# A change to a kernel

A Trainium2 kernel in raw Bass. Each change is traced through the code before it is run; then its result is given, and at the end why.

## The inputs

From the reference program:

~~~python
D_MODEL = 1024
BATCH = 1
SEQ = 256
DEPTH = 2
HEAD_DIM = 128
MOBA_HEADS = 4
RET_HEADS = 4
MOBA_BLOCK = 256
MOBA_TOPK = 3
MOBA_QCHUNK = 32
RET_CHUNK = 128
CONV_WIDTH = 3
PEER_HEADS = 8
PEER_NKEYS = 128
PEER_NEXPERTS = PEER_NKEYS * PEER_NKEYS
PEER_TOPK = 16
PEER_DKEY = 256
PEER_TOKCHUNK = 128
ROPE_THETA = 10000.0
EPS = 1e-6
N_EVEN = (DEPTH + 1) // 2
N_ODD = DEPTH // 2
MOBA_W = MOBA_HEADS * HEAD_DIM
RET_W = RET_HEADS * HEAD_DIM
EVEN_SPLITS = (MOBA_W, MOBA_W, MOBA_W, RET_W, RET_W, RET_W, RET_W)
EVEN_IN = sum(EVEN_SPLITS)
EVEN_OUT_IN = MOBA_W + RET_W
DEPTH_2 = 1
N_META = 16
BLOCK = 128
PAD_FRONT = BLOCK - N_META
HEAD_DIM_2 = 64
FOX_HEADS = 8
SWA_Q_HEADS = 8
SWA_KV_HEADS = 2
WINDOW = 128
N_BUCKETS = 32
MAX_DISTANCE = 128
D_FF = 2816
NEG = -1e30
FORGET_BIAS_INIT = 2.0
FOX_W = FOX_HEADS * HEAD_DIM_2
SWA_QW = SWA_Q_HEADS * HEAD_DIM_2
SWA_KVW = SWA_KV_HEADS * HEAD_DIM_2
D_IN = 3 * FOX_W + FOX_HEADS + SWA_QW + 2 * SWA_KVW + 2 * D_MODEL
def setup_inputs(seed=0):
    out = dict(first_inputs(seed))
    for name, value in second_inputs(seed + 1).items():
        if name != "x":
            out[name + "_2"] = value
    return out
def setup_inputs(seed=0):
    import zlib
    import numpy as np
    out = dict(_drawn_inputs(seed))
    spreads = {}
    factors = {'norm_ffn': 4.555,
     'forget_bias_2': 38.912,
     'fox_q_norm_2': 3.734,
     'fox_k_norm_2': 4.102,
     'swa_q_norm_2': 5.887,
     'swa_k_norm_2': 5.759,
     'swa_sinks_2': 8.0}
    for name, (base, spread) in spreads.items():
        noise = np.random.default_rng([zlib.crc32(name.encode()), seed]).standard_normal(out[name].shape)
        drawn = base * np.exp(spread * noise) if base else spread * noise
        out[name] = __import__('jax').numpy.asarray(drawn.astype(out[name].dtype))
    for name, factor in factors.items():
        out[name] = (out[name] * factor).astype(out[name].dtype)
    return out
~~~

## The kernel

This version passes the check below. Parts that the changes do not touch are left out, as marked.

~~~python
from contextlib import ExitStack
import numpy as np
import concourse.bass as bass
from concourse import mybir
ALU = mybir.AluOpType
ACT = mybir.ActivationFunctionType
AX = mybir.AxisListType
F32 = mybir.dt.float32
F32R = mybir.dt.float32r
F16 = mybir.dt.float16
U32 = mybir.dt.uint32
P = 128
D = 1024
K = D // P
S = 256
META = 16
TA = META + S
XS = slice(META, TA)
ALL = slice(0, TA)
# ... lines 20 to 34 left out
FF = 2816
FC = FF // P
FOXH = 8
HD2 = 64
DX = 384
DM = 272
# ... lines 41 to 46 stand in the diff
    ("inner", 0), ("decay", 0), ("inner", 1), ("decay", 1), ("proj", 10),
    ("outer", 0), ("unit", 0), ("outer", 1), ("rot", 10), ("unit", 1), ("scale", 0), ("scale", 1), ("proj", 14),
    ("rot", 14), ("val", 3),
    ("inner", 2), ("decay", 2), ("proj", 11),
    ("outer", 2), ("unit", 2), ("scale", 2), ("rot", 11), ("proj", 15),
# ... lines 52 to 89 left out
COPIES = 32
# ... lines 91 to 100 left out
SEGMENTS = [("up", None, 0, 24), ("upcoef", None, 16, 24), ("down", 0, None, 8), ("pair", 8, 48, 32), ("pair", 40, 80, 24),
# ... lines 102 to 121 left out
SLOTS_OF = {"up": 1, "upcoef": 1, "pair": 2, "down": 1}
# ... lines 123 to 135 left out
W0 = {}
_n = 0
for _name, _count in STAGES:
    W0[_name] = _n
    _n += _count
def plan_slots():
    slots, base = [], {}
    def linear(name, items, kinds, array, first=0):
        base[name] = len(slots)
        n = first
        for i, (kind, j) in enumerate(items):
            if kind in kinds:
                for _ in range(2 if kind == "val" else 1):
                    slots.append((array, n, D, ("item", W0[name] + i)))
                    n += 1
    parts_used = [0]
    def out(name, array, widths):
        base[name] = len(slots)
        for c in range(K):
            for part, width in enumerate(widths):
                used = ("item", W0[name] + c)
                if part < len(widths) - 1:
                    used = ("part", parts_used[0])
# ... lines 159 to 190 left out
SLOTS, SLOT0 = plan_slots()
# ... lines 192 to 195 left out
CONST = {}
# ... lines 197 to 207 left out
        self.sem, self.n = sem, 0
    def up(self):
        self.n += 1
        return 1
def build(nc, a):
    with ExitStack() as ctx:
        def sb(name, shape, dt=F32):
            return ctx.enter_context(nc.sbuf_tensor(name, shape, dt))
        def sem(name):
            return ctx.enter_context(nc.semaphore(name))
# ... lines 218 to 223 stand in the diff
        const = sb("const", [P, N_CONST])
        rstd = sb("rstd", [P, TA])
        lead_gain = sb("lead_gain", [P, 2, K])
        desk = sb("desk", [P, 3 * 2 * (P + 4 * HALF)])
        normed = desk[:, 0:K * TA].rearrange("p (k t) -> p k t", k=K)
        product = sb("product", [P, 2, S])
# ... lines 230 to 238 left out
        square_sum = gate_b.rearrange("p k t -> p (k t)")[:, 0:TA]
        square = gate_b.rearrange("p k t -> p (k t)")[:, TA:3 * TA].rearrange("p (b t) -> p b t", b=2)
        by_token = desk[:, 0:NT * D].rearrange("p (t d) -> p t d", t=NT)
        spare = gate_b.rearrange("p k t -> p (k t)")[:, 3 * TA:3 * TA + S]
        gate2 = [desk[:, 0:K * S].rearrange("p (k t) -> p k t", k=K), gate_b]
# ... lines 244 to 252 stand in the diff
        acc = ctx.enter_context(nc.psum_tensor("acc", [P, 4, 512], F32))
        work = ctx.enter_context(nc.psum_tensor("work", [P, 4, 512], F32))
        def cst(name, rows=P):
            lo, hi = CONST[name]
            return const[0:rows, lo:hi]
        ident, iota = cst("ident"), cst("iota")
        act_gates = cst("causal")[:, 0:S // 4].rearrange("p (j t) -> p j t", t=BLOCK)
        gains = cst("gains").rearrange("p (n k) -> p n k", k=K)
# ... lines 261 to 263 left out
        used = {}
# ... lines 265 to 283 left out
        silu1 = view("even", [HEADS, S])
        scores1 = view("even", [4, S])
        prob1 = view("even", [2, NT, S])
        inner1 = view("even", [2, 384])
        ret1 = view("even", [HEADS, S])
# ... lines 289 to 294 stand in the diff
        u_pad = view("odd", [2, S + 2])
        y_tmp = view("odd", [2, 2, S])
        used["peer"] = HELD * S
# ... lines 298 to 315 left out
        coef = arena[:, HELD * S:].rearrange("p (g t f) -> p g t f", t=S, f=BLOCK)
# ... lines 317 to 322 stand in the diff
        used["lead"] = 16384
        squares = view("lead", [K, TA])
        squares4 = view("lead", [K, S])
        raw7_hi, raw7_lo = [view("lead", [K, S], arena_parts) for _ in range(2)]
        qk2 = view("mix", [QK2, TA])
# ... lines 328 to 353 left out
        mix_y = view("after", [2, S])
        mix_t = view("after", [2, 2, S])
        x_in = [sem("x_in0"), sem("x_in1")]
        early_in, meta_in = sem("early_in"), sem("meta_in")
# ... lines 358 to 363 left out
        squares_ready, plain_ready, lead_ready = sem("squares_ready"), sem("plain_ready"), sem("lead_ready")
# ... lines 365 to 371 left out
        normed_ready, stream_ready = sem("normed_ready"), sem("stream_ready")
        turned_ready = sem("turned_ready")
        first_hi, first_lo, first_square = sem("first_hi"), sem("first_lo"), sem("first_square")
# ... lines 375 to 385 left out
        ff_ready = sem("ff_ready")
# ... lines 387 to 390 left out
        branch_ready, branch_sum, branch_hi = sem("branch_ready"), sem("branch_sum"), sem("branch_hi")
        first_turned, second_turned, back_done = sem("first_turned"), sem("second_turned"), sem("back_done")
        gains_ready, lead_hi, lead_lo, lead_square = sem("gains_ready"), sem("lead_hi"), sem("lead_lo"), sem("lead_square")
        sum_ready, sum_done, root_ready, silu_ready = sem("sum_ready"), sem("sum_done"), sem("root_ready"), sem("silu_ready")
        meta_scaled, square4_ready = sem("meta_scaled"), sem("square4_ready")
# ... lines 396 to 400 left out
        vec = Tally(sem("vec_step"))
# ... lines 402 to 412 left out
        def plain(n, k, cols):
            return gate_b[:, k, :] if n in (1, 3) else normed[:, k, cols]
# ... lines 415 to 440 left out
        def product3(pe, out, n, k, hi, lo, start, stop, **more):
            m = n % RING
            w_hi, w_lo = ring_hi[:, m, k * P:(k + 1) * P], ring_lo[:, m, k * P:(k + 1) * P]
            pe.matmul(out, w_hi, hi, start=start, stop=False, **more)
            pe.matmul(out, w_hi, lo, start=False, stop=False, **more)
            return pe.matmul(out, w_lo, hi, start=False, stop=stop, **more)
# ... lines 447 to 454 left out
        def _(sp):
            def load(n):
                src, width = source(n)
# ... lines 458 to 460 left out
            def expert_loads(l):
                for x, (kind, e, h, steps) in enumerate(SEGMENTS):
                    base, per = SLOT0[f"expert{l}.{x}"], 4 * SLOTS_OF[kind]
# ... lines 464 to 502 left out
        def _(pool):
# ... lines 504 to 542 left out
            pool.dma_start(a["scratch"].rearrange("q h d -> h q d"),
                           table_out[0:FOXH, :].unsqueeze(1).to_broadcast([FOXH, COPIES, DTAB])).then_inc(table_stored, 16)
# ... lines 545 to 550 left out
            for t in range(NT):
                n = P * (t + 1)
                for lo, width, first in ((META, n, 255 - P * t), (0, META, DX + 255 - P * t)):
                    for q in range(0, P, COPIES):
                        src = bass.AP(a["scratch"].tensor, first - q, [[FOXH * DTAB - 1, COPIES], [DTAB, FOXH], [1, width]])
                        pool.dma_start(bias2[q:q + COPIES, t, :, lo:lo + width], src).then_inc(bias_in, 16)
        @block.tensor
        def _(pe):
            def norm(n, cols):
                w = W0[f"norm{n}"]
                wait_bank(pe, w)
# ... lines 562 to 568 stand in the diff
                    pe.wait_ge(lo_ready, n + 1)
                for k in range(K):
                    if ready is not None:
                        pe.wait_ge(ready, k + 1)
                        if k == 0:
                            pe.wait_ge(half_lo, 1)
                        elif k == K // 2:
# ... lines 576 to 582 stand in the diff
                pe.wait_ge(lo_ready, n + 2)
                for k in range(K):
                    pe.wait_ge(ready, count + k + 1)
                    for x in range(2):
                        mm = product3(pe, work[:, (w + x) % 4, 0:width], n + x, k, hi[:, k, cols], lo[:, k, cols], k == 0, k == K - 1)
                        if k == K - 1:
                            mm.then_inc(bank_done[(w + x) % 4], 1)
                    then(k)
            def project_raw(w, n, x, cols):
                project_two(w, n, slice(0, S), raw_ready, K * SUMMED.index(x), *raw_parts[x], lambda k: k == 2 and norm(x, cols))
            def values(w, n, slots, tiles):
                wait_bank(pe, w)
                pe.wait_ge(lo_ready, n + slots)
                m = n % RING
                assert m + slots <= RING
                for t, lo in enumerate(tiles):
# ... lines 599 to 605 stand in the diff
                mm.then_inc(bank_done[w % 4], 1)
            def even():
                n = SLOT0["even"]
                for kind, j in EVEN_ITEMS:
                    w = even_bank(kind, j) if (kind, j) in EVEN_BANKS else None
# ... lines 611 to 623 stand in the diff
                        pe.wait_ge(first_sum, 1)
                        pe.matmul(acc[:, 0, 0:S], cst("inv_d"), squares[:, 0, XS], start=True, stop=True).then_inc(first_done, 1)
# ... lines 626 to 684 left out
            def linear(name, hi, lo, width, ready, blocks=K, first=range(K)):
                n = SLOT0[name]
                for c in range(K):
                    w = W0[name] + c
                    wait_bank(pe, w)
                    for y, k in enumerate([*first, *range(K, blocks)] if c == 0 else range(blocks)):
                        if k % K == 0:
                            pe.wait_ge(lo_ready, n + k // K + 1)
                        if c == 0:
                            pe.wait_ge(*ready(k))
                        mm = product3(pe, work[:, w % 4, 0:width], n + k // K, k % K, hi(k), lo(k), y == 0, y == blocks - 1)
                        if k % K == K - 1 and k < blocks - 1 and blocks > K:
                            mm.then_inc(part_used, 1)
                    mm.then_inc(bank_done[w % 4], 1)
                    n += -(-blocks // K)
            def mix_out():
                n, w0, soon = SLOT0["mixout"], W0["mixout"], K - 3
                order = [(c, k) for ks in (range(soon), range(soon, K)) for c in range(2) for k in ks] + [(c, k) for c in range(2, K) for k in range(K)]
                for c, k in order:
                    w = w0 + c
                    if k == 0:
                        wait_bank(pe, w)
# ... lines 707 to 713 stand in the diff
                n = SLOT0[f"query{l}"]
# ... lines 715 to 737 left out
                def up(n, w, i=0, slots=4, step=1):
# ... lines 739 to 745 stand in the diff
                    pe.wait_ge(lo_ready, i * slots + (n + 1))
# ... lines 747 to 754 left out
                def coefficients(w, count):
                    b = count % 4
                    wait_bank(pe, w)
                    pe.wait_ge(hots_ready, count + 1)
                    if b == 0:
                        pe.wait_ge(act_gated, count // 4 + 1)
# ... lines 761 to 765 left out
                pe.wait_ge(normed_ready, K * (l + 1))
                for x, (kind, e, h, steps) in enumerate(SEGMENTS):
                    w0, base = W0[f"expert{l}.{x}"], SLOT0[f"expert{l}.{x}"]
                    if kind == "upcoef":
                        for q in range(K * BESIDE):
                            u, k = q // K, q % K
                            if k == 0:
# ... lines 773 to 779 stand in the diff
                                c = q // 3
# ... lines 781 to 816 left out
            def sum_squares(l):
                width = TA if l else S
                def add(k):
                    pe.wait_ge(lead_square, l * (K + 1) + k + 1)
                    mm = pe.matmul(acc[:, 0, 0:width], cst("inv_d"), squares[:, k, TA - width:TA], start=(k == 0), stop=(k == K - 1))
                    if k == K - 1:
                        mm.then_inc(sum_done, 1)
                def then(k):
                    if k:
                        add(k - 1)
                    if k == K - 1:
# ... lines 828 to 840 stand in the diff
                    if x == 1 and i == 24:
# ... lines 842 to 851 stand in the diff
                for i, (kind, j) in enumerate(MIX_ITEMS):
                    w = w0 + i
                    cols = XS if j < 4 or 8 <= j < 12 else ALL
                    width = cols.stop - cols.start
                    if kind == "forget":
                        wait_bank(pe, w)
                        for k in range(K):
                            mm = pe.matmul(work[0:FOXH, w % 4, 0:TA], w_forget[:, k, :], normed[:, k, ALL], start=(k == 0), stop=(k == K - 1))
                        mm.then_inc(bank_done[w % 4], 1)
                    elif kind == "proj":
                        if j == 0:
                            project_raw(w, n, 6, ALL)
# ... lines 864 to 879 stand in the diff
                        pe.wait_ge(*freed(w0 + MIX_ITEMS.index(("vproj", j))))
                        for t, (lo, count) in enumerate(((0, P), (P, P), (S, META))):
                            mm = pe.transpose(work[0:count, w % 4, t * P:(t + 1) * P], val2raw[:, j % 2, lo:lo + count], ident)
# ... lines 883 to 889 left out
                    else:
                        pe.wait_ge(const2_in, 16 * 7)
                        wait_bank(pe, w)
                        lo, hi = ((0, DX), (DX, DTAB))[j]
                        pe.matmul(work[0:FOXH, w % 4, 0:hi - lo], table[0:NB + 1, :], onehot[0:NB + 1, lo:hi], start=True, stop=True).then_inc(bank_done[w % 4], 1)
# ... lines 895 to 984 left out
        def _(act):
# ... lines 986 to 990 left out
            def norm(n, cols, beside=lambda k: None):
# ... lines 992 to 996 left out
                act.wait_ge(*done(w))
# ... lines 998 to 1004 stand in the diff
                    split_to(SLOT0[name] + (c + 1) * widths - 1)
            def load_root():
                act.activation(small[:, 6:7], eps_col, ACT.Sqrt)
            def split_and_square(name, n, cols, widths=1):
                width = cols.stop - cols.start
                load_root()
                for c in range(K + 1):
                    if c < K:
                        split_to(SLOT0[name] + (c + 1) * widths - 1)
                    if c:
                        k = c - 1
                        act.wait_ge(*freed(W0[name] + k))
                        act.activation(raw_parts[n][0][:, k, :], stream[:, k, XS], ACT.Copy, scale=gains[:, n, k:k + 1]).then_inc(raw_lead, 1)
                        if k >= 3:
                            act.wait_ge(square_used, (K - 1) * SUMMED.index(n) + k - 2)
                        act.activation(square[:, k % 2, 0:width] if k else square_sum[:, 0:width], stream[:, k, cols], ACT.Square).then_inc(squares_ready, 1)
            def empty(w, dst, src, func=ACT.Copy):
                act.wait_ge(*done(w))
                act.activation(dst, src, func).then_inc(bank_free[w % 4], 1)
            def first_parts():
                load_root()
# ... lines 1026 to 1032 stand in the diff
                        act.wait_ge(landed[0], 16)
                        act.activation(ring_hi[:, 0, D // 2:D], ring[:, 0, D // 2:D], ACT.Copy).then_inc(hi_ready, 1)
                        ahead[0] = 1
                split_to(-1)
                for k in range(K):
                    act.activation(squares[:, k, XS], stream[:, k, XS], ACT.Square).then_inc(first_square, 1)
            def even():
# ... lines 1040 to 1113 left out
            def peer(l):
# ... lines 1115 to 1117 left out
                def first_queries(k):
                    if k == 0:
                        split_to(n + 1)
                    elif k in (3, 4):
                        empty(w + k - 3, query[:, k - 3, :], work[:, (w + k - 3) % 4, 0:S])
# ... lines 1123 to 1131 stand in the diff
                    if kind == "query":
                        if j < 2:
# ... lines 1134 to 1141 left out
                def gate_exp(t):
                    act.wait_ge(*freed(W0[f"query{l}"] + QUERY_ITEMS.index(("rstd", 0))))
                    act.wait_ge(gate_diff_ready, NT * l + t + 1)
                    act.activation(chosen[:, t, 2, :].rearrange("p (k h) -> p h k", h=PH), pair[:, t, :].rearrange("p (h k) -> p h k", k=TOPK), ACT.Exp, scale=small[:, 2 + t:3 + t]).then_inc(gate_exp_ready, 1)
# ... lines 1146 to 1183 left out
                for x, (kind, e, h, steps) in enumerate(SEGMENTS):
# ... lines 1185 to 1190 left out
                    w0, base = W0[f"expert{l}.{x}"], SLOT0[f"expert{l}.{x}"]
# ... lines 1192 to 1238 left out
                    else:
# ... lines 1240 to 1245 stand in the diff
                lead_norm(l)
            def lead_norm(l):
                n, cols = (SLOT0["odd"], XS) if l == 0 else (SLOT0["ffn1"], ALL)
                load_root()
                if l:
                    act.activation(squares[:, :, 0:META], stream[:, :, 0:META], ACT.Square).then_inc(lead_square, 1)
# ... lines 1252 to 1258 stand in the diff
                act.wait_ge(sum_done, l + 1)
                if l:
                    act.activation(rstd[:, 0:META], acc[:, 0, 0:META], ACT.Sqrt, bias=eps_col)
                act.activation(rstd[:, cols.stop - cols.start - S:cols.stop - cols.start], acc[:, 0, cols.stop - cols.start - S:cols.stop - cols.start], ACT.Sqrt,
                               bias=eps_col if l == 0 else eps2_col).then_inc(root_ready, 1)
            def odd():
                for i, (kind, c) in enumerate(ODD_ITEMS):
                    split_to(SLOT0["odd"] + i)
                    if kind == "cgate":
                        w = W0["odd"] + i
                        if c >= 2:
                            act.wait_ge(*freed(W0["odd"] + ODD_ITEMS.index(("value", c - 2))))
# ... lines 1271 to 1364 left out
            def attend():
# ... lines 1366 to 1378 left out
                def turn_copy(w, u, i):
# ... lines 1380 to 1384 left out
                    else:
                        act.wait_ge(*done(w))
                        act.activation(prob2[:, h % 2, 0, t, :], work[:, w % 4, 0:P], ACT.Copy)
                        act.activation(prob2[0:META, h % 2, 1, t, :], work[0:META, w % 4, P:2 * P], ACT.Copy).then_inc(bank_free[w % 4], 1)
# ... lines 1389 to 1392 left out
            def branch():
                split_to(SLOT0["branch"])
# ... lines 1395 to 1401 stand in the diff
            act.wait_ge(memset_done, 3)
            first_parts()
            even()
# ... lines 1405 to 1420 left out
        def _(dve):
# ... lines 1422 to 1424 left out
            def split_to(n):
                while ahead[0] < len(SLOTS) and ahead[0] <= n + AHEAD:
# ... lines 1427 to 1433 stand in the diff
            def norm(n, cols, beside=lambda k: None):
# ... lines 1435 to 1445 left out
                for k in range(K + 1):
                    beside(k)
                    if k < K:
                        dve.scalar_tensor_tensor(plain(n, k, cols), stream[:, k, cols], gains[:, n, k:k + 1], rstd[:, 0:width], ALU.mult, ALU.mult
# ... lines 1450 to 1463 stand in the diff
                            part = slice(first, first + D // 2)
                            dve.wait_ge(ready, n)
                            dve.tensor_tensor(ring_lo[:, 0, part], ring[:, 0, part], ring_hi[:, 0, part].bitcast(F32), ALU.subtract).then_inc(done_sem, 1)
                        ahead[0] = 1
                split_to(-1)
                dve.tensor_tensor(root4, gains[:, 4, :], gains[:, 4, :], ALU.mult).then_inc(gains_ready, 1)
                dve.tensor_tensor(gain45, gains[:, 4, :], gains[:, 5, :], ALU.mult).then_inc(vec.sem, vec.up())
            def even():
# ... lines 1472 to 1590 left out
            def add_square(n, k, cols):
                width = cols.stop - cols.start
                hi, lo = raw_parts[n]
# ... lines 1594 to 1635 left out
            def choose(l):
# ... lines 1637 to 1648 left out
                for t in range(NT):
# ... lines 1650 to 1681 left out
                    for x in range(2):
# ... lines 1683 to 1688 left out
                        dve.tensor_tensor(rank_key.rearrange("p r (k h) -> p r k h", h=PH), rank_hot.rearrange("p r (k h) -> p r k h", h=PH),
                                          best_f[:, t, x, :, :].unsqueeze(2).to_broadcast(shape), ALU.mult).then_inc(vec.sem, vec.up())
# ... lines 1691 to 1705 left out
                    dve.tensor_tensor(gate, gate, psum8[:, t, 0, :].unsqueeze(2).to_broadcast([P, PH, TOPK]), ALU.mult).then_inc(picks_ready, 1)
            def peer(l):
# ... lines 1708 to 1719 stand in the diff
                    dve.wait_ge(*freed(W0[f"turn{l}"] + t))
# ... lines 1721 to 1723 left out
                dve.tensor_tensor(gates16[:, :, 1, :], by_block(gate_rest), gates16[:, :, 0, :], ALU.subtract).then_inc(vec.sem, vec.up())
# ... lines 1725 to 1729 left out
                def one_hots(count, tok, w):
# ... lines 1731 to 1734 left out
                    if b == 0 and count:
                        dve.wait_ge(act_gated, count // 4)
# ... lines 1737 to 1772 left out
                for x, (kind, e, h, steps) in enumerate(SEGMENTS):
                    if x == 0:
                        continue
                    w0, base = W0[f"expert{l}.{x}"], SLOT0[f"expert{l}.{x}"]
# ... lines 1777 to 1795 left out
                    def four(at, i):
                        for j in range(at, at + 4):
                            if e is not None:
                                weigh(e + j, i)
                            for y in range(slots):
# ... lines 1801 to 1809 stand in the diff
                    dve.tensor_copy(by_token[:, 1, half * 512:(half + 1) * 512], acc[:, 2 * half + 1, :]).then_inc(second_turned, 1)
                lead_norm(l)
            def lead_norm(l):
                n, width = (SLOT0["odd"], S) if l == 0 else (SLOT0["ffn1"], TA)
                for k in range(K + 1):
                    if k < K:
                        dve.wait_ge(back_done, l * K + 2 * (k // 2) + 2)
                        dve.tensor_tensor(stream[:, k, XS], stream[:, k, XS], acc[:, k // 2, (k % 2) * S:(k % 2 + 1) * S], ALU.add).then_inc(stream_block, 1)
# ... lines 1818 to 1825 stand in the diff
                split_to(n + 1)
# ... lines 1827 to 1829 left out
                if l == 0:
                    dve.tensor_tensor(spare, rstd[:, 0:S], rstd[:, 0:S], ALU.mult).then_inc(vec.sem, vec.up())
                    step()
            def odd():
# ... lines 1834 to 1865 left out
            def feed_forward(x, cols):
                width = cols.stop - cols.start
                for i, (kind, c) in enumerate(FFN_ITEMS):
                    split_to(SLOT0[f"ffn{x}"] + i)
                    w = W0[f"ffn{x}"] + i
                    if kind == "ffgate":
# ... lines 1872 to 1883 left out
                        elif c > 13:
                            k = c - 14
                            dve.scalar_tensor_tensor(stream[:, k, XS], stream[:, k, XS], gains[:, 4, k:k + 1], spare, ALU.mult, ALU.mult).then_inc(vec.sem, vec.up())
                    else:
                        dve.wait_ge(*done(w))
                        dve.tensor_tensor(ff_hid[:, c % 2, 0:width], work[:, w % 4, 0:width], rstd[:, 0:width], ALU.mult).then_inc(bank_free[w % 4], 1)
                        dve.wait_ge(*freed(w))
# ... lines 1891 to 1897 stand in the diff
                    split_to(n + k - 1)
                if k % 2 == 0 and k < K:
# ... lines 1900 to 1902 left out
                    dve.tensor_tensor(qk2raw[:, j, 0:S], work[:, w % 4, 0:S], rstd[:, XS], ALU.mult).then_inc(bank_free[w % 4], 1)
            def mix():
# ... lines 1905 to 1907 left out
                for i, (kind, j) in enumerate(MIX_ITEMS):
# ... lines 1909 to 1935 left out
                    elif kind == "table":
                        lo, hi = ((0, DX), (DX, DTAB))[j]
# ... lines 1938 to 1941 left out
            def attend():
                def out(w, u):
                    x, h = u // FOXH, u % FOXH
                    half = slice((h % 2) * HD2, (h % 2 + 1) * HD2)
                    src = work[half, w % 4, 0:S]
# ... lines 1947 to 1957 left out
                def beside(u):
                    split_to(SLOT0["gates"] + (u - 1) // 2)
                    if 5 <= u < 5 + SWA_PARTS:
                        whole, highs, lows = swa_part(u - 5)
                        dve.wait_ge(swa_hi, u - 4)
                        for low in lows:
                            ins = dve.tensor_tensor(low, whole, highs[0].bitcast(F32), ALU.subtract)
                        ins.then_inc(swa_lo, 1)
                dve.wait_ge(*freed(W0["mix"] + MIX_ITEMS.index(("turnf", 0))))
                soft_rows(ATT_ITEMS, "att", scores2, HEADS * NT, term, lambda u: META + P * (u % NT + 1), lambda u: u >= FOXH * NT, out,
                          beside)
# ... lines 1969 to 1975 stand in the diff
                    split_to(SLOT0["branch"] + c)
                    dve.wait_ge(gate_ready, 2 * (c // 2) + 2)
                    for x in range(2):
                        dve.wait_ge(*done(w + x))
                        dve.tensor_tensor(mix_t[:, b, x, :], work[:, (w + x) % 4, 0:S], gate2[x][:, c, :], ALU.mult).then_inc(bank_free[(w + x) % 4], 1)
# ... lines 1981 to 1984 left out
                    if c >= 2:
                        dve.wait_ge(branch_ready, c - 1)
                    dve.tensor_tensor(mix_y[:, b, :], mix_t[:, b, 0, :], mix_t[:, b, 1, :], ALU.add).then_inc(branch_sum, 1)
# ... lines 1988 to 2022 left out
    cols = np.arange(TA)
# ... lines 2024 to 2038 left out
def kernel(**inputs):
# ... lines 2040 to 2048 left out
    gains = [x["norm_mix"][0], x["norm_ffn"][0], x["norm_mix"][1], x["norm_ffn"][1], x["final_norm"],
# ... lines 2050 to 2093 left out
    aps["scratch"] = nc.dram_tensor("bias_by_distance", [COPIES, FOXH, DTAB], F32, kind="Internal").ap()
# ... lines 2095 to 2098 left out
~~~

## The check

Each version is built for the chip and then run in the instruction-level simulator with its race detector on. The run must end, and the outputs must be finite and agree with the reference within bounds. A version can fail by a data race, a semaphore race, a deadlock, NaN or inf, wrong values, a read of memory that it has not written, or a refusal by the build. The simulator fills memory that was never written with NaN and refuses most reads of bytes that still belong to an earlier tile. The race detector takes semaphore waits and drains, with what follows from them, as order. Queue order serves between TensorE's matmuls and transposes, except in the row-tile case below; on another engine it does not order a compute instruction's write after an earlier compute instruction's read, whatever the distance. It also counts as data races, when nothing orders them, two engines on one PSUM bank and 32-partition quadrant, reads included; two matmuls from different row tiles of one tiling mode into one bank and quadrant; and two Pool instructions in which different Q7 cores both read or both write the same 16 partitions, the cores being counted from each operand's start partition. A wait on an engine's compute instruction covers its earlier compute instructions. Most reads of SBUF or PSUM bytes last written under another tensor's name are refused, padding included.

## Change 1, to the kernel above

~~~diff
--- before.py
+++ after.py
@@ -41,6 +41,7 @@
 DTAB = DX + DM
 NB = 32
 HALF_ROW = 32
+LINE = 32
 EVEN_ITEMS = [
     ("proj", 8), ("tree", 0), ("proj", 12), ("gate", 0), ("sum", 0), ("rstd", 0), ("proj", 9), ("rot", 8), ("rot", 12), ("proj", 13), ("turnr", 0),
     ("rot", 9), ("rot", 13), ("val", 2),
@@ -218,6 +219,7 @@
         stream = sb("stream", [P, K, TA])
         normed_parts = [sb(f"normed_{x}", [P, K * TA], F32R) for x in ("hi", "lo")]
         normed_hi, normed_lo = [x[:, 0:K * TA].rearrange("p (k t) -> p k t", k=K) for x in normed_parts]
+        text_hi, text_lo = [x[:, LINE // 4:LINE // 4 + K * S].rearrange("p (k t) -> p k t", k=K) for x in normed_parts]
         ring = sb("ring", [P, RING, D])
         ring_hi = sb("ring_hi", [P, RING, D], F32R)
         ring_lo = sb("ring_lo", [P, RING, D], F32R)
@@ -244,9 +246,11 @@
         picks = sb("picks", [P, 4, S], F16)
         gate_rest = rstd[:, 0:S]
         gates16 = picks[:, 2:4, :].rearrange("p x s -> p (x s)").rearrange("p (k x t) -> p k x t", x=2, t=BLOCK)
+        scaled = picks.rearrange("p x s -> p (x s)").bitcast(F32)[:, 0:K * META].rearrange("p (k t) -> p k t", k=K)
         keys2 = sb("keys2", [P, NKEYS, 2], F16)
         small = sb("small", [P, 16])
         ranks = sb("ranks", [P, TOPK, 4], F16)
+        sb("before_arena", [P, 80])
         with nc.sbuf_tensor("arena", [P, ARENA], F32) as arena:
             pass
         arena_parts = sb("arena_parts", [P, ARENA], F32R)
@@ -289,6 +293,7 @@
         ret1t = view("even", [HEADS, S])
         ret_square = view("even", [NT, P])
         ret_stat = view("even", [HEADS, NT])
+        used["even"] += 120
         att1_hi, att1_lo = [view("even", [2 * HEADS, S], arena_parts) for _ in range(2)]
         z2_hi, z2_lo = [view("odd", [K, S], arena_parts) for _ in range(2)]
         cg = view("odd", [2, S])
@@ -317,6 +322,8 @@
         kept = gate_b.rearrange("p k t -> p (k t)")
         coef_later = gate_b.rearrange("p k t -> p (k t)").rearrange("p (b g t f) -> p b g t f", b=2, t=STEP_TOKENS, f=BLOCK)
         ff_hi, ff_lo = [view("ffn", [FC, TA], arena_parts) for _ in range(2)]
+        ff_text_hi = ff_hi.rearrange("p c t -> p (c t)")[:, 0:FC * S].rearrange("p (c t) -> p c t", c=FC)
+        ff_text_lo = ff_lo.rearrange("p c t -> p (c t)")[:, LINE:LINE + FC * S].rearrange("p (c t) -> p c t", c=FC)
         ff_hid = view("ffn", [2, TA])
         ff_silu = view("ffn", [2, TA])
         ff_gate = view("ffn", [2, TA])
@@ -562,7 +569,7 @@
                 width = cols.stop - cols.start
                 pe.wait_ge(square_used, (K - 1) * (SUMMED.index(n) + 1))
                 pe.matmul(work[:, w % 4, 0:width], cst("inv_d"), square_sum[:, 0:width], start=True, stop=True).then_inc(bank_done[w % 4], 1)
-            def project(w, n, cols, hi=normed_hi, lo=normed_lo, ready=None):
+            def project(w, n, cols, hi, lo, ready=None):
                 width = cols.stop - cols.start
                 wait_bank(pe, w)
                 if ready is None:
@@ -576,7 +583,7 @@
                             pe.wait_ge(lo_ready, n + 1)
                     mm = product3(pe, work[:, w % 4, 0:width], n, k, hi[:, k, cols], lo[:, k, cols], k == 0, k == K - 1)
                 mm.then_inc(bank_done[w % 4], 1)
-            def project_two(w, n, cols, ready, count, hi=normed_hi, lo=normed_lo, then=lambda k: None):
+            def project_two(w, n, cols, ready, count, hi, lo, then=lambda k: None):
                 width = cols.stop - cols.start
                 wait_bank(pe, w)
                 wait_bank(pe, w + 1)
@@ -599,7 +606,7 @@
                     for k in range(K):
                         w_hi, w_lo = [x[:, m:m + slots, k * P:(k + 1) * P] for x in (ring_hi, ring_lo)]
                         out = work[:, w % 4, t * slots * P:(t + 1) * slots * P]
-                        x_hi, x_lo = [x[:, k * TA + lo:k * TA + lo + P] for x in normed_parts]
+                        x_hi, x_lo = [x[:, k, lo:lo + P] for x in (text_hi, text_lo)]
                         pe.matmul(out, x_hi, w_hi, start=(k == 0), stop=False)
                         pe.matmul(out, x_hi, w_lo, start=False, stop=False)
                         mm = pe.matmul(out, x_lo, w_hi, start=False, stop=(k == K - 1))
@@ -611,13 +618,13 @@
                     bank = work[:, w % 4, :] if w is not None else None
                     h, t = j // NT, j % NT
                     if kind == "proj":
-                        project(w, n, XS, ready=first_lo if n == SLOT0["even"] else None)
+                        project(w, n, slice(0, S), text_hi, text_lo, ready=first_lo if n == SLOT0["even"] else None)
                         n += 1
                     elif kind == "gate":
-                        project(w, n, XS)
+                        project(w, n, slice(0, S), text_hi, text_lo)
                         n += 1
                     elif kind == "val":
-                        values(w, n, 2, [META, META + P])
+                        values(w, n, 2, [0, P])
                         n += 2
                     elif kind == "sum":
                         pe.wait_ge(const_in, 32)
@@ -707,7 +714,7 @@
                         pe.wait_ge(lo_ready, n + c + 1)
                     if c == 0:
                         pe.wait_ge(branch_ready, k + 1)
-                    mm = product3(pe, work[:, w % 4, 0:S], n + c, k, normed_hi[:, k, XS], normed_lo[:, k, XS], k == 0, k == K - 1)
+                    mm = product3(pe, work[:, w % 4, 0:S], n + c, k, text_hi[:, k, :], text_lo[:, k, :], k == 0, k == K - 1)
                     if k == K - 1:
                         mm.then_inc(bank_done[w % 4], 1)
             def peer(l):
@@ -739,7 +746,7 @@
                     pe.wait_ge(bank_free[w % 4], i * step + w // 4)
                     pe.wait_ge(lo_ready, i * slots + (n + 1))
                     for k in range(K):
-                        mm = product3(pe, work[:, w % 4, 0:S], n, k, normed_hi[:, k, XS], normed_lo[:, k, XS], k == 0, k == K - 1)
+                        mm = product3(pe, work[:, w % 4, 0:S], n, k, text_hi[:, k, :], text_lo[:, k, :], k == 0, k == K - 1)
                     mm.then_inc(bank_done[w % 4], 1)
                 def down(n, e, i=0, slots=4):
                     pe.wait_ge(chunk_ready, i * 4 + (l * CHUNKS + e + 1))
@@ -773,7 +780,7 @@
                                 if u >= 4:
                                     pe.wait_ge(beside_free, l * BESIDE + u - 3)
                                 pe.wait_ge(lo_ready, base + u + 1)
-                            mm = product3(pe, acc[:, u % 4, 0:S], base + u, k, normed_hi[:, k, XS], normed_lo[:, k, XS], k == 0, k == K - 1)
+                            mm = product3(pe, acc[:, u % 4, 0:S], base + u, k, text_hi[:, k, :], text_lo[:, k, :], k == 0, k == K - 1)
                             if k == K - 1:
                                 mm.then_inc(beside_done, 1)
                             if q % 3 == 2:
@@ -828,13 +835,13 @@
                         add(k)
                 return then
             def odd():
-                project_two(W0["odd"], SLOT0["odd"], XS, lead_lo, 0, then=sum_squares(0))
+                project_two(W0["odd"], SLOT0["odd"], slice(0, S), lead_lo, 0, text_hi, text_lo, then=sum_squares(0))
                 for i in range(2, len(ODD_ITEMS)):
-                    project(W0["odd"] + i, SLOT0["odd"] + i, XS)
+                    project(W0["odd"] + i, SLOT0["odd"] + i, slice(0, S), text_hi, text_lo)
             def feed_forward(x, cols):
                 w, n = W0[f"ffn{x}"], SLOT0[f"ffn{x}"]
                 if x == 1:
-                    project_two(w, n, cols, lead_lo, K, then=sum_squares(1))
+                    project_two(w, n, cols, lead_lo, K, normed_hi, normed_lo, then=sum_squares(1))
                 else:
                     project_raw(w, n, 7, cols)
                 for i in range(2, len(FFN_ITEMS)):
@@ -842,10 +849,11 @@
                         pe.wait_ge(sum_ready, 1)
                         pe.matmul(acc[:, 1, 0:S], cst("inv_d"), squares4[:, 0, :], start=True, stop=True).then_inc(sum_done, 1)
                     if x == 1:
-                        project(w + i, n + i, cols)
+                        project(w + i, n + i, cols, normed_hi, normed_lo)
                     else:
                         project(w + i, n + i, slice(0, S), *raw_parts[7])
-                linear(f"ffn{x}out", lambda k: ff_hi[:, k, cols], lambda k: ff_lo[:, k, cols], cols.stop - cols.start,
+                hi, lo = (ff_hi, ff_lo) if x == 1 else (ff_text_hi, ff_text_lo)
+                linear(f"ffn{x}out", lambda k: hi[:, k, :], lambda k: lo[:, k, :], cols.stop - cols.start,
                        lambda k: (ff_ready, FC * (x - 1) + k + 1), FC)
             def mix():
                 w0, n = W0["mix"], SLOT0["mix"]
@@ -864,16 +872,16 @@
                         elif 1 < j < RAW_QUERIES:
                             project(w, n, slice(0, S), *raw_parts[6])
                         elif j == RAW_QUERIES:
-                            project_two(w, n, cols, normed_ready, 2 * K)
+                            project_two(w, n, cols, normed_ready, 2 * K, normed_hi, normed_lo)
                         elif j > RAW_QUERIES + 1:
-                            project(w, n, cols)
+                            project(w, n, cols, normed_hi, normed_lo)
                         n += 1
                     elif kind == "mean":
                         wait_bank(pe, w)
                         pe.wait_ge(qksq_ready, j + 1)
                         pe.matmul(work[:, w % 4, 0:width], cst("inv_half"), qk2sq[:, j % BEHIND, 0:width], start=True, stop=True).then_inc(bank_done[w % 4], 1)
                     elif kind == "vproj":
-                        project(w, n, ALL)
+                        project(w, n, ALL, normed_hi, normed_lo)
                         n += 1
                     elif kind == "vturn":
                         wait_bank(pe, w)
@@ -998,7 +1006,7 @@
                 act.activation(rstd[:, 0:width], work[:, w % 4, 0:width], ACT.Sqrt, bias=eps_col).then_inc(bank_free[w % 4], 1)
                 for k in range(K if n != 7 else 0):
                     act.wait_ge(plain_ready, K * NORMS.index(n) + k + 1)
-                    act.activation(normed_hi[:, k, cols], plain(n, k, cols), ACT.Copy).then_inc(lead_ready, 1)
+                    act.activation(normed_hi[:, k, cols] if n == 6 else text_hi[:, k, :], plain(n, k, cols), ACT.Copy).then_inc(lead_ready, 1)
                     beside(k)
             def split_all(name, widths=1):
                 for c in range(K):
@@ -1026,7 +1034,7 @@
                 act.wait_ge(gains_in, 16)
                 for k in range(K):
                     act.wait_ge(x_in[2 * k // K], 16)
-                    act.activation(normed_hi[:, k, XS], stream[:, k, XS], ACT.Copy, scale=gains[:, 0, k:k + 1]).then_inc(first_hi, 1)
+                    act.activation(text_hi[:, k, :], stream[:, k, XS], ACT.Copy, scale=gains[:, 0, k:k + 1]).then_inc(first_hi, 1)
                     if k == 3:
                         act.wait_ge(half_in, 16)
                         act.activation(ring_hi[:, 0, 0:D // 2], ring[:, 0, 0:D // 2], ACT.Copy).then_inc(half_hi, 1)
@@ -1123,9 +1131,6 @@
                     elif k == 6:
                         split_to(n + 2)
                 norm(2 * l + 1, XS, first_queries)
-                if l:
-                    act.wait_ge(meta_scaled, 1)
-                    act.activation(normed_hi[:, :, 0:META], product[:, 0, 0:K * META].rearrange("p (k t) -> p k t", k=K), ACT.Copy).then_inc(meta_scaled, 1)
                 n += 2
                 for i, (kind, j) in enumerate(QUERY_ITEMS):
                     w = W0[f"query{l}"] + i
@@ -1240,6 +1245,9 @@
                         with act.Fori(0, steps // 4 - 1) as i:
                             four(4, i)
                 ahead[0] = SLOT0[f"expert{l}.{len(SEGMENTS) - 1}"] + SEGMENTS[-1][3] + AHEAD
+                if l:
+                    act.wait_ge(meta_scaled, 1)
+                    act.activation(normed_hi[:, :, 0:META], scaled, ACT.Copy).then_inc(meta_scaled, 1)
                 act.wait_ge(chunk_used, (l + 1) * CHUNKS)
                 for half in range(2):
                     act.activation(by_token[:, 0, half * 512:(half + 1) * 512], acc[:, 2 * half, :], ACT.Copy).then_inc(first_turned, 1)
@@ -1252,7 +1260,7 @@
                 for k in range(K):
                     gain = gains[:, 2, k:k + 1] if l == 0 else gain45[:, k:k + 1]
                     act.wait_ge(stream_block, l * K + k + 1)
-                    act.activation(normed_hi[:, k, XS], stream[:, k, XS], ACT.Copy, scale=gain).then_inc(lead_hi, 1)
+                    act.activation(text_hi[:, k, :] if l == 0 else normed_hi[:, k, XS], stream[:, k, XS], ACT.Copy, scale=gain).then_inc(lead_hi, 1)
                     act.activation(squares[:, k, XS], stream[:, k, XS], ACT.Square, scale=1.0 if l == 0 else root4[:, k:k + 1]).then_inc(lead_square, 1)
                 split_to(n)
                 split_to(n + 1)
@@ -1395,7 +1403,7 @@
                 for c in range(K):
                     split_to(SLOT0["branch"] + c + 1)
                     act.wait_ge(branch_sum, c + 1)
-                    act.activation(normed_hi[:, c, XS], mix_y[:, c % 2, :], ACT.Copy).then_inc(branch_hi, 1)
+                    act.activation(text_hi[:, c, :], mix_y[:, c % 2, :], ACT.Copy).then_inc(branch_hi, 1)
             first_weights, _ = source(0)
             act.dma_start(ring[:, 0, 0:D // 2], first_weights[:, 0:D // 2]).then_inc(half_in, 16)
             act.dma_start(ring[:, 0, D // 2:D], first_weights[:, D // 2:D]).then_inc(landed[0], 16)
@@ -1427,7 +1435,7 @@
                     if not any(ahead[0] in r for r in POOL_SLOTS):
                         split_lo(dve, ahead[0])
                     ahead[0] += 1
-            def parts(k, cols, src, ready, hi=normed_hi, lo=normed_lo):
+            def parts(k, cols, src, ready, hi, lo):
                 dve.tensor_copy(hi[:, k, cols], src).then_inc(vec.sem, vec.up())
                 step()
                 dve.tensor_tensor(lo[:, k, cols], src, hi[:, k, cols].bitcast(F32), ALU.subtract).then_inc(ready, 1)
@@ -1450,14 +1458,14 @@
                                                  ).then_inc(plain_ready, 1)
                     if k:
                         dve.wait_ge(lead_ready, first + k)
-                        dve.tensor_tensor(normed_lo[:, k - 1, cols], plain(n, k - 1, cols), normed_hi[:, k - 1, cols].bitcast(F32), ALU.subtract
-                                          ).then_inc(normed_ready, 1)
+                        hi, lo = [x[:, k - 1, cols] for x in (normed_hi, normed_lo)] if n == 6 else [x[:, k - 1, :] for x in (text_hi, text_lo)]
+                        dve.tensor_tensor(lo, plain(n, k - 1, cols), hi.bitcast(F32), ALU.subtract).then_inc(normed_ready, 1)
             def first_parts():
                 dve.wait_ge(gains_in, 16)
                 for k in range(K):
                     dve.wait_ge(x_in[2 * k // K], 16)
                     dve.wait_ge(first_hi, k + 1)
-                    dve.scalar_tensor_tensor(normed_lo[:, k, XS], stream[:, k, XS], gains[:, 0, k:k + 1], normed_hi[:, k, XS].bitcast(F32), ALU.mult, ALU.subtract
+                    dve.scalar_tensor_tensor(text_lo[:, k, :], stream[:, k, XS], gains[:, 0, k:k + 1], text_hi[:, k, :].bitcast(F32), ALU.mult, ALU.subtract
                                              ).then_inc(first_lo, 1)
                     if k == 3:
                         for first, ready, n, done_sem in ((0, half_hi, 1, half_lo), (D // 2, hi_ready, 1, lo_ready)):
@@ -1708,12 +1716,6 @@
                 split_to(SLOT0[f"query{l}"])
                 norm(2 * l + 1, XS, lambda k: k == 3 and split_to(SLOT0[f"query{l}"] + 1))
                 split_to(SLOT0[f"query{l}"] + 2)
-                if l:
-                    dve.wait_ge(meta_in, 16)
-                    scaled = product[:, 0, 0:K * META].rearrange("p (k t) -> p k t", k=K)
-                    dve.tensor_tensor(scaled, stream[:, :, 0:META], gains[:, 5, :].unsqueeze(2).to_broadcast([P, K, META]), ALU.mult).then_inc(meta_scaled, 1)
-                    dve.wait_ge(meta_scaled, 2)
-                    dve.tensor_tensor(normed_lo[:, :, 0:META], scaled, normed_hi[:, :, 0:META].bitcast(F32), ALU.subtract).then_inc(vec.sem, vec.up())
                 choose(l)
                 split_lo(dve, SLOT0[f"expert{l}.1"])
                 for t in range(NT):
@@ -1801,9 +1803,15 @@
                                 n = base + j * slots + lead + y
                                 if n >= base + lead:
                                     split_lo(dve, n, i, 4 * slots)
+                    if l and x == len(SEGMENTS) - 1:
+                        dve.wait_ge(meta_in, 16)
+                        dve.tensor_tensor(scaled, stream[:, :, 0:META], gains[:, 5, :].unsqueeze(2).to_broadcast([P, K, META]), ALU.mult).then_inc(meta_scaled, 1)
                     four(0, 0)
                     with dve.Fori(0, steps // 4 - 1) as i:
                         four(4, i)
+                if l:
+                    dve.wait_ge(meta_scaled, 2)
+                    dve.tensor_tensor(normed_lo[:, :, 0:META], scaled, normed_hi[:, :, 0:META].bitcast(F32), ALU.subtract).then_inc(vec.sem, vec.up())
                 ahead[0] = SLOT0[f"expert{l}.{len(SEGMENTS) - 1}"] + SEGMENTS[-1][3] + AHEAD
                 dve.wait_ge(chunk_used, c0 + CHUNKS)
                 for half in range(2):
@@ -1818,8 +1826,8 @@
                     if k:
                         gain = gains[:, 2, k - 1:k] if l == 0 else gain45[:, k - 1:k]
                         dve.wait_ge(lead_hi, l * K + k)
-                        dve.scalar_tensor_tensor(normed_lo[:, k - 1, XS], stream[:, k - 1, XS], gain, normed_hi[:, k - 1, XS].bitcast(F32), ALU.mult, ALU.subtract
-                                                 ).then_inc(lead_lo, 1)
+                        hi, lo = [x[:, k - 1, :] for x in (text_hi, text_lo)] if l == 0 else [x[:, k - 1, XS] for x in (normed_hi, normed_lo)]
+                        dve.scalar_tensor_tensor(lo, stream[:, k - 1, XS], gain, hi.bitcast(F32), ALU.mult, ALU.subtract).then_inc(lead_lo, 1)
                 dve.wait_ge(stream_block, K * (l + 1))
                 dve.engine_nop().then_inc(stream_ready, 1)
                 split_to(n)
@@ -1891,7 +1899,7 @@
                         dve.wait_ge(silu_ready, FC * (x - 1) + c + 1)
                         dve.tensor_tensor(ff_hid[:, c % 2, 0:width], ff_hid[:, c % 2, 0:width], ff_silu[:, c % 2, 0:width], ALU.mult).then_inc(vec.sem, vec.up())
                         step()
-                        parts(c, cols, ff_hid[:, c % 2, 0:width], ff_ready, ff_hi, ff_lo)
+                        parts(c, slice(0, width), ff_hid[:, c % 2, 0:width], ff_ready, *((ff_hi, ff_lo) if x == 1 else (ff_text_hi, ff_text_lo)))
             def first_rows(k):
                 n = SLOT0["mix"]
                 if k in (3, 4):
@@ -1969,7 +1977,7 @@
             def branch():
                 def low_part(c):
                     dve.wait_ge(branch_hi, c + 1)
-                    dve.tensor_tensor(normed_lo[:, c, XS], mix_y[:, c % 2, :], normed_hi[:, c, XS].bitcast(F32), ALU.subtract).then_inc(branch_ready, 1)
+                    dve.tensor_tensor(text_lo[:, c, :], mix_y[:, c % 2, :], text_hi[:, c, :].bitcast(F32), ALU.subtract).then_inc(branch_ready, 1)
                 for c in range(K):
                     w = W0["branch"] + 2 * c
                     b = c % 2
~~~

### Trace

**Step 1. The diff, hunk by hunk.**
- `LINE = 32`, a new constant.
- `text_hi/lo`: a packed `[K, 256]` view of `normed_parts`, starting at element 8.
- `scaled` moves to a bitcast view of `picks`; `before_arena` adds 80 floats.
- `used["even"] += 120` shifts `att1_hi/lo`.
- `ff_text_hi/lo`: packed views of `ff_hi/lo`, the low one offset by 32.
- `project`, `project_two`, `parts`: `hi`/`lo` lose their defaults; call sites follow.
- `values`, even items, `mix_out`, `up`, the beside products and `odd` read `text_*`.
- `feed_forward`, `mix`: explicit operands; the ffn2 output reads `ff_text_*`.
- ACT and DVE `norm`, `first_parts`, `lead_norm`, `branch`: text layout except norm 6 and lead 1.
- META scaling in `peer(1)` moves from before the queries to the last expert segment and after it.

**Step 2. Bounds and addresses of the new views.** `normed_parts` holds 8·272 = 2176 elements per partition. Text runs from 8 to 8 + 2048 = 2056, inside. Block k is 8+256k to 264+256k: block 0 is 8..264, block 4 is 1032..1288, block 7 is 1800..2056. Text blocks are disjoint from one another, but block k shares bytes with normed blocks at 272k, META columns included. `ff_lo` holds 22·272 = 5984; the text low view ends at 32 + 5632 = 5664, and the high view at 5632. All starts are multiples of 4 bytes, as the Trainium skill's SBUF page requires of fp32 operands.

**Step 3. Does every text reader meet a text writer?** `first_parts` writes `text_hi[:, k, :]` and `text_lo[:, k, :]` from `stream[:, k, XS]`. Even projections read `slice(0, S)` of text, `values` reads tiles `[0, P]` instead of `[META, META + P]`: the same tokens. Norms 1 and 3 take the text branch (`if n == 6 else text_hi`), and `up` and the beside products read text. `lead_norm(0)` writes text and `odd` reads it with `lead_lo`. `branch` writes text and `mix_out` reads text. Layouts agree at each pair.

**Step 4. The normed readers.** Norm 6 writes `normed_hi[:, k, cols]`, and `mix` passes `normed_hi, normed_lo` for the projections past the raw queries, and for `vproj`. `lead_norm(1)` writes XS of normed, and ffn1 reads it with `cols` ALL. The query and gates products of TensorE lie in left-out lines. A query call relying on the dropped defaults would raise; `first_queries` empties two query banks while norm is still under way, which fits queries fed from raw parts. No printed call lacks its operands.

**Step 5. Can one layout overwrite the other while still read?**
- Norm 3 into text: `odd`'s reads precede its outputs, from which the later stream is formed.
- Norm 6 into normed: ffn1 inputs are consumed before `ffn1out`.
- `branch` into text over norm 6's blocks: ACT waits `branch_sum`, which follows `dve.wait_ge(*done(w + x))` on branch products. Those stand after gates on TensorE if that queue runs gates first; a later gate would read all k blocks, so the old per-block write already needed that order. The new footprint touches blocks c−1 and c rather than c alone, and the same whole-queue wait covers both, for a wait on an engine's compute instruction covers its earlier compute instructions.

**Step 6. Why META moved, and is the move safe?** Norm 3's text blocks now cover META columns: normed META of k=1 is 272..288, inside text block 1 (264..520). Had META stayed early, it would have corrupted text. The new ACT write `normed_hi[:, :, 0:META]` stands after the segment loop. Could an `up` still be reading text? ACT's handling of the expert results lies largely in left-out lines; each up result needs emptying before its down product, and a wait on that bank covers earlier TensorE reads. DVE writes `normed_lo` META only after `meta_scaled >= 2`, incremented by that ACT instruction, so the same order follows for the low half.

**Step 7. Waits of the removed blocks.** The removed ones were `meta_in >= 16`, `meta_scaled >= 1` and `meta_scaled >= 2`; all three reappear. DVE increments to 1 before `four(0, 0)` of the last segment, ACT waits 1 after its loop and increments to 2, DVE waits 2 after its own loop. DVE's last segment does not need anything ACT issues after its loop, so no cycle. Only two increments exist, one ordered behind the other.

**Step 8. Are META results alive at ffn1?** `lead_norm(1)` writes only XS of normed, 272k+16 to 272k+272, leaving META. TensorE's wait on `lead_lo` at K + 1 covers the earlier DVE write of `normed_lo` META, and through DVE's wait, ACT's high write. Text leftovers are fully replaced across 0..2176.

**Step 9. `scaled` in `picks`.** `picks` has 4·256 fp16 = 2048 bytes. `scaled` takes 8·16 fp32 = 512 bytes: exactly row 0. `gates16` is rows 2 and 3, so untouched. Row 0 presumably feeds `one_hots`. Is it still needed in the last segment? The segment list's end is left out; the printed segments hold one `upcoef`, so hots ending before the last segment is plausible. Does anything order the DVE write after DVE's own earlier row-0 reads? Queue order does not serve here. `hots_ready` gates TensorE's coefficient products, and the later weights depend on them; the DVE wait that closes that chain is in left-out lines. This stays the least proven access. `scaled` is written under the name `picks`, then read by ACT after `meta_scaled >= 1` and by DVE after 2, so those reads are ordered.

**Step 10. ffn2.** `parts(c, slice(0, width), ...)` with width 256 writes `ff_text_*[:, c, 0:256]`; `linear` reads `[:, k, :]` of width 256 after `ff_ready` at 22·(x−1)+k+1. For c = 0, 11 and 21 writer and reader use the same view. For x = 1 the full 272 columns are used. ffn1's reads of `ff_hi` are long over.

**Step 11. Padding and space.** `before_arena` costs 320 bytes and is never read; `used["even"]` adds 480 bytes to one phase's layout. `lead` alone reaches 16384 + 2176 + 3·2048 = 24704 floats, while the printed even views are small, so growth there is unlikely to pass `ARENA`. The SBUF total cannot be formed.

**Step 12. Weighing.** Layouts, bounds, counters and the META chain close. The riskiest new access is DVE's write of `scaled` over `picks` row 0; its reads close with `meta_scaled`, while its order behind the one-hot reads rests on unseen lines. Should a fault exist, a data race there would be the first met. The forecast is a pass.

Verdict before the run: it passes the check (chance of passing: 77 in 100).

### Result

The version passed the check.

## Why change 1 passed

A near version read memory that it had not written, or went out of bounds:

~~~text
RuntimeError: Attempt to read data for sbuf tensor arena_parts (id: 26) accessed memory that's potentially conflicting with
  - arena (line 254, 
~~~

From that version to this one:

~~~diff
--- before.py
+++ after.py
@@ -1900,5 +1900,5 @@
                         dve.tensor_tensor(ff_hid[:, c % 2, 0:width], ff_hid[:, c % 2, 0:width], ff_silu[:, c % 2, 0:width], ALU.mult).then_inc(vec.sem, vec.up())
                         step()
-                        parts(c, cols, ff_hid[:, c % 2, 0:width], ff_ready, ff_hi, ff_lo)
+                        parts(c, slice(0, width), ff_hid[:, c % 2, 0:width], ff_ready, *((ff_hi, ff_lo) if x == 1 else (ff_text_hi, ff_text_lo)))
             def first_rows(k):
                 n = SLOT0["mix"]
~~~

The place most easily broken is the second feed-forward's hidden state. `linear` now reads `hi[:, k, :]` from `ff_text_hi` and `ff_text_lo`, packed 256 to a block, so the writer must be packed too: `parts(c, slice(0, width), ..., *((ff_hi, ff_lo) if x == 1 else (ff_text_hi, ff_text_lo)))`. With width 256, block c is written and read over the same elements, and `ff_ready` orders them.

The near version differs only in that line: it wrote `ff_hi[:, c, cols]`. The ffn2 call is not printed; taking `cols` as XS, block c landed at 272c+16 to 272c+272, while the reader's block 0 was elements 0..255. Elements 0..15 were not written in this phase, nor were 272..287, inside the reader's block 1. The message, a read of `arena_parts` conflicting with `arena`, says that such bytes were last written under the other name, by some phase sharing that memory. The first high block is the likely read; the message names no view.

The deciding rule, in the check's text and the message: most reads of SBUF or PSUM bytes last written under another tensor's name are refused. The version before change 1 read the padded view with the same `cols` it wrote. The META chain also holds: `dve.wait_ge(meta_scaled, 2)` stands before the low write.

On a chip. No chip run of this version is shown, and a pass in the simulator leaves that open.

The trace in hindsight. The forecast was right. Step 10 decided it, pairing `parts(c, slice(0, width), ...)` with the `[:, k, :]` reads, though it did not say that a padded write would leave gaps holding another name's bytes. Steps 4, 5, 6, 9 and 11 rested partly on left-out lines. The pass settles for the simulator step 9's doubt about `scaled` over row 0 of `picks`, and step 4's about calls relying on the dropped defaults; the lines that order the one-hot reads remain unprinted.

To carry over. When a padded view is replaced by a packed one in memory shared under two tensor names, pair every writer with every reader by view and column slice, and compute the gaps that a writer left in the old layout would leave.
